# A change to a kernel

A Trainium2 kernel in Tile for eight cores. Each change is traced through the code before it is run; then its result is given, and at the end why.

## The inputs

From the reference program:

~~~python
D_MODEL = 1024
BATCH = 1
SEQ = 1024
DEPTH = 2
CHUNK = 64
N_A_LAYERS = DEPTH // 2
N_B_LAYERS = DEPTH - N_A_LAYERS
HEAD_DIM = 64
MEM_TOKENS = 256
MEM_HEADS = 4
MEM_WIDTH = MEM_HEADS * HEAD_DIM
MIX_WIDTH = D_MODEL
LRU_WIDTH = MIX_WIDTH - MEM_WIDTH
RG_BLOCKS = 8
RG_BLOCK_WIDTH = LRU_WIDTH // RG_BLOCKS
CONV_WIDTH = 4
RG_C = 8.0
SWA_HEADS = LRU_WIDTH // HEAD_DIM
SWA_KV_HEADS = 4
SWA_GROUP = SWA_HEADS // SWA_KV_HEADS
SWA_Q_WIDTH = SWA_HEADS * HEAD_DIM
SWA_KV_WIDTH = SWA_KV_HEADS * HEAD_DIM
WINDOW = 128
WINDOW_CHUNKS = WINDOW // CHUNK
BAND = WINDOW_CHUNKS * CHUNK
D_FF = 4 * D_MODEL
N_BUCKETS = 32
MAX_DISTANCE = 128
EPS = 1e-6
NEG_INF = -1e30
kernel_name = 'yoco_rglru_swa_sink_hybrid'
~~~

The reference program's inputs, by name, type and shape, before any split over the cores:

~~~text
x: bfloat16 [1, 1024, 1024]
mem: bfloat16 [1, 256, 1024]
mem_norm_g: bfloat16 [1024]
mix_norm_g: bfloat16 [2, 1024]
mlp_norm_g: bfloat16 [2, 1024]
w_mem_kv: bfloat16 [2, 1024, 512]
w_out: bfloat16 [2, 1024, 1024]
w1: bfloat16 [2, 1024, 4096]
w2: bfloat16 [2, 4096, 1024]
a_w_in: bfloat16 [1, 1024, 1792]
a_conv_w: bfloat16 [1, 4, 768]
a_conv_b: bfloat16 [1, 768]
a_gx_w: bfloat16 [1, 8, 96, 96]
a_gx_b: bfloat16 [1, 768]
a_ga_w: bfloat16 [1, 8, 96, 96]
a_ga_b: bfloat16 [1, 768]
a_lambda: bfloat16 [1, 768]
kv_norm_g: bfloat16 [1024]
w_kv_shared: bfloat16 [1024, 512]
b_w_in: bfloat16 [1, 1024, 1024]
b_sinks: bfloat16 [1, 12]
rel_bias: bfloat16 [32, 12]
final_norm_g: bfloat16 [1024]
~~~

## The kernel

This version passes the check below. Parts that the changes do not touch are left out, as marked.

~~~python
import numpy as np
from concourse import mybir, bass
from concourse.libnrt import PhysicalAddress, get_dma_mask_from_physical, logical_to_physical_core_id
from concourse.masks import make_identity
BF = mybir.dt.bfloat16
F16 = mybir.dt.float16
F32 = mybir.dt.float32
AF = mybir.ActivationFunctionType
ALU = mybir.AluOpType
AX = mybir.AxisListType
ENG = mybir.EngineType
ARS = AF.Abs_reciprocal_sqrt
D = 1024
EPS = 1e-6
FI = 256.0
def input_shard_spec():
    return {
        "w1": (None, None, "hbm"),
        "w2": (None, "hbm", None),
        "w_mem_kv": ("core_a", None, ("core_b", "hbm")),
    }
def _buckets(rel):
    n = -rel
    half = 16
    ret = (n < 0).astype(np.int32) * half
    n = np.abs(n)
    large = 8 + (np.log(np.maximum(n, 1) / 8) / np.log(128 / 8) * 8).astype(np.int32)
    large = np.minimum(large, half - 1)
    return ret + np.where(n < 8, n, large)
def _phys(arm, r):
    lg = arm.logical
    return logical_to_physical_core_id(lg - lg % 8 + r, arm.node_id_4, trn_type="TRN2")
def _mask(arm, a, b):
    return get_dma_mask_from_physical(_phys(arm, a), _phys(arm, b))
def _send(cc, arm, dst, src, sem, target):
    pr = _phys(arm, target)
    pa = PhysicalAddress.from_phys(pr)
    m = get_dma_mask_from_physical(arm.pa.phys, pr)
    cc.remote_dma(dst, src, remote_sem=sem, pid=pa.pnc, routing_id=pa.rid, dma_engine_mask=m)
def _inc(arm, a, b):
    return bin(_mask(arm, a, b)).count("1")
def kernel(tc, ins, outs):
    nc = tc.nc
    V, S, T, G, SP = nc.vector, nc.scalar, nc.tensor, nc.gpsimd, nc.sync
    mtab = np.zeros((8, 16), np.float32)
    for r in range(8):
        mtab[r, :8] = np.arange(8) < r
        mtab[r, 8] = r > 0
        mtab[r, 9] = -8e30 if r == 0 else 0.0
    oh = np.zeros((32, 192), np.float32)
    bk = _buckets(np.arange(191) - 127)
    oh[bk, np.arange(191)] = 8.0
    mtab_d = nc.inline_tensor(mtab, name="mtab")
    oh_d = nc.inline_tensor(oh, name="onehot")
    fd = nc.dram_tensor("fbias", [12, 192], BF)
    gath = nc.dram_tensor("gath", [8, 128, 1024], BF)
    with tc.sbuf_pool(name="c", bufs=1) as cp, tc.sbuf_pool(name="w", bufs=1) as wp, \
         tc.sbuf_pool(name="b", bufs=6) as bp, tc.sbuf_pool(name="m", bufs=1) as mp, \
         tc.psum_pool(name="ps", bufs=4) as pp, tc.psum_pool(name="acc", bufs=4) as ap_:
        def ps(shape, dt=F32):
            return pp.tile(shape, dt, name="ps", tag="ps")
        def acc(shape=(128, 4, 128)):
            return [ap_.tile(list(shape), F32, name="acc", tag="acc") for _ in range(2)]
        def big(shape, dt=F32, name="big"):
            return bp.tile(shape, dt, name=name, tag="big")
        ident = cp.tile([128, 128], F16, name="ident")
        identb = cp.tile([128, 128], BF, name="identb")
        identS = cp.tile([128, 128], F16, name="identS")
        onesb = cp.tile([128, 128], BF, name="onesb")
        jm = cp.tile([128, 128], BF, name="jm")
        swp = cp.tile([128, 128], F16, name="swp")
        dumm = cp.tile([1, 8], F32, name="dumm")
        kvs = cp.tile([128, 256], F16, name="kvs")
        kvg = cp.tile([128, 8, 256], F16, name="kvg")
        pk = cp.tile([128, 12], F32, name="pk")
        pkg = cp.tile([128, 8, 12], F32, name="pkg")
        hown = cp.tile([128, 9, 128], F16, name="hown")
        hoth = cp.tile([128, 9, 128], F16, name="hoth")
        psend = cp.tile([128, 1024], F16, name="psend")
        precv = cp.tile([128, 1024], F16, name="precv")
        ksend = cp.tile([128, 2, 64], F16, name="ksend")
        kh = cp.tile([128, 2, 64], F16, name="kh")
        vown = cp.tile([128, 256], F16, name="vown")
        vb0 = cp.tile([128, 256], F16, name="vb0")
        vr = cp.tile([64, 256], F16, name="vr")
        xown = cp.tile([128, 1024], BF, name="xown", tag="xown")
        xhal = big([3, 1024], BF, name="xhal")
        mt = cp.tile([128, 16], F32, name="mt")
        gr16 = cp.tile([16, 128], BF, name="gr16")
        grm = cp.tile([8, 128], BF, name="grm")
        gr = cp.tile([24, 128], BF, name="gr")
        cw30 = cp.tile([30, 128], BF, name="cw30")
        xrT = cp.tile([128, 6, 131], F16, name="xrT", tag="xrT")
        xcT = cp.tile([128, 6, 128], F16, name="xcT")
        dg = cp.tile([128, 6, 4, 128], BF, name="dg", tag="dg")
        gw = cp.tile([128, 2, 3, 2, 384], BF, name="gw", tag="gw")
        brow = cp.tile([6, 3, 128], BF, name="brow")
        bsel = cp.tile([6, 6, 128], BF, name="bsel")
        onesf = cp.tile([128, 128], F32, name="onesf")
        dgr = mp.tile([128, 128], F32, name="dgr", tag="KT")
        dgh = mp.tile([3, 4], F32, name="dgh")
        st0 = mp.tile([128, 2], F32, name="st0")
        memt = big([128, 2, 1024], BF, name="memt")
        rb = cp.tile([32, 12], BF, name="rb")
        skb = cp.tile([128, 12], BF, name="skb")
        ohf = cp.tile([32, 192], F32, name="ohf")
        ohs = cp.tile([32, 192], BF, name="ohs")
        fsb = cp.tile([12, 192], BF, name="fsb")
        wm = wp.tile([128, 8, 128], BF, name="wm")
        win = wp.tile([128, 8, 1792], BF, name="win", tag="win")
        wo = wp.tile([128, 8, 1024], BF, name="wo", tag="wo")
        gT = cp.tile([128, 48], F32, name="gT")
        gmix0, gmix1, gmem, gmlp0, gmlp1, gkv = (gT[:, 8 * i:8 * i + 8] for i in range(6))
        cwT = cp.tile([128, 30], F32, name="cwT")
        AA = cp.tile([128, 6, 9], F32, name="AA")
        HH = cp.tile([128, 6, 9], F32, name="HH")
        cs = cp.tile([128, 6], F32, name="cs")
        sk8 = cp.tile([128, 12], F32, name="sk8")
        aw = ins["a_w_in"][0].rearrange("(k p) c -> p k c", p=128)
        def table(func):
            S.activation(dumm[:, 4:5], dumm[:, 0:1], func)
        hist = []
        def sync_dep(inst, on, why):
            tc.add_manual_dep(inst.ins, on.ins.name, mybir.DependencyInfo(mybir.DependencyClass.Sync, mybir.DependencyReason.DATA), reason=why)
        def wdma(out, in_, depth=3, after=None):
            i = SP.dma_start(out=out, in_=in_)
            if len(hist) >= depth:
                sync_dep(i, hist[-depth], "bounded prefetch")
            if after is not None:
                sync_dep(i, after, "prefetch window")
            hist.append(i)
            return i
        def load_w1(l, qs, first=None):
            out = []
            for q in qs:
                t = wp.tile([128, 8, 512], BF, name="w1", tag=f"w1{q}")
                src = ins["w1"][l].rearrange("(k p) c -> p k c", p=128)
                for h in range(2):
                    wdma(t[:, :, h * 256:h * 256 + 256], src[:, :, q * 512 + h * 256:q * 512 + h * 256 + 256], after=first)
                    first = None
                out.append(t)
            return out
        def load_w2(l):
            out = []
            for q in range(4):
                t = wp.tile([128, 4, 1024], BF, name="w2", tag=f"w2{q}")
                for h in range(2):
                    r0_ = q * 512 + h * 256
                    wdma(t[:, 2 * h:2 * h + 2, :], ins["w2"][l, r0_:r0_ + 256, :].rearrange("(k p) c -> p k c", p=128))
                out.append(t)
            return out
        def transp(xn, idn, dt):
            t = ps([128, 8, 128], dt)
            for k in range(8):
                T.transpose(t[:, k, :], xn[:, k * 128:(k + 1) * 128], idn[:])
            return t
        def evac_g(dst, src, g, k0=0, n=8, dve=5):
            w = src.shape[2]
            V.tensor_tensor(dst[:, k0:k0 + dve, :], src[:, 0:dve, :], g[:, k0:k0 + dve].unsqueeze(2).to_broadcast([128, dve, w]), ALU.mult)
            for i in range(dve, n):
                S.activation(dst[:, k0 + i, :], src[:, i, :], AF.Copy, scale=g[:, k0 + i:k0 + i + 1])
        def evac_h(dst, A, g, i):
            for j in (0, 2):
                k = 4 * i + j
                V.tensor_tensor(dst[:, k:k + 2, :], A[i][:, j:j + 2, :], g[:, k:k + 2].unsqueeze(2).to_broadcast([128, 2, 128]), ALU.mult)
        def evac_T(dst, A, g):
            for i in range(2):
                evac_h(dst, A, g, i)
        def rstd_bcast(sq, w, tag):
            t = ps([128, w])
            for k in range(8):
                T.matmul(t[:], lhsT=onesb[:], rhs=sq[:, k, :], start=(k == 0), stop=(k == 7))
            r = mp.tile([128, w], F32, name="rb_", tag=tag)
            S.activation(r[:], t[:], ARS, scale=1.0 / D, bias=EPS)
            return r
        with tc.manual_schedule(), tc.collective(
                replica_groups=[list(range(8))],
                shared_outs=[kvg[:], pkg[:], hoth[:], precv[:], kh[:], vr[:], gath[1:8]], sems=15) as cc:
            s_kv, s_rg, s_h0, s_p0, s_hal, s_hv, s_h1, s_p1, *s_o = cc.sems
            V.memset(gw[:].rearrange("p a b c d -> p (a b c d)").bitcast(F32), 0.0)
            S.dma_start(out=cw30[24:30, :], in_=ins["a_lambda"][0].rearrange("(n c) -> n c", c=128))
            S.dma_start(out=cw30[0:24, :], in_=ins["a_conv_w"][0].rearrange("w (n c) -> (w n) c", c=128))
            S.dma_start(out=gr16[:], in_=ins["mix_norm_g"].rearrange("l (k p) -> (l k) p", p=128))
            SP.dma_start(out=win[:, 0:2, 768:1152], in_=aw[:, 0:2, 768:1152])
            pid = SP.partition_id()
            SP.dma_start(out=xown[:], in_=ins["x"][0, bass.ds(pid * 128, 128), :])
            pm = ((pid + 7) % 8)
            SP.dma_start(out=xhal[:], in_=ins["x"][0, bass.ds(pm * 128 + 125, 3), :])
            SP.dma_start(out=win[:, 2:8, 768:1152], in_=aw[:, 2:8, 768:1152])
            SP.dma_start(out=mt[:], in_=mtab_d[bass.ds(pid, 1), :].to_broadcast([128, 16]))
            def load_gate(j, wn, sel):
                src = ins[wn][0].rearrange("(g m) h k -> m h g k", g=2)
                for m, i, p0, p1, h0 in [((0, 0, 0, 96, 0), (1, 0, 96, 128, 0), (1, 1, 0, 64, 32), (2, 1, 64, 128, 0), (2, 2, 0, 32, 64), (3, 2, 32, 128, 0))[e] for e in sel]:
                    SP.dma_start(out=gw[p0:p1, j, i, :, 96 * m:96 * m + 96], in_=src[m, h0:h0 + p1 - p0, :, :])
            def load_bias(j, bn):
                SP.dma_start(out=brow[:, j, :], in_=ins[bn][0].rearrange("(n c) -> n c", c=128))
            SP.dma_start(out=win[:, :, 1152:1536], in_=aw[:, :, 1152:1536])
            load_bias(0, "a_conv_b")
            load_gate(0, "a_ga_w", range(3))
            SP.dma_start(out=memt[:], in_=ins["mem"][0].rearrange("(t p) d -> p t d", p=128))
            load_gate(0, "a_ga_w", range(3, 6))
            load_bias(1, "a_ga_b")
            load_bias(2, "a_gx_b")
            SP.dma_start(out=grm[:], in_=ins["mem_norm_g"].rearrange("(k p) -> k p", p=128))
            wdma(win[:, :, 0:384], aw[:, :, 0:384])
            load_gate(1, "a_gx_w", range(6))
            SP.dma_start(out=wm[:], in_=ins["w_mem_kv"][0].rearrange("(k p) c -> p k c", p=128))
            wdma(win[:, :, 384:768], aw[:, :, 384:768])
            SP.dma_start(out=gr[0:16, :], in_=ins["mlp_norm_g"].rearrange("l (k p) -> (l k) p", p=128))
            SP.dma_start(out=gr[16:24, :], in_=ins["kv_norm_g"].rearrange("(k p) -> k p", p=128))
            SP.dma_start(out=win[:, :, 1536:1792], in_=aw[:, :, 1536:1792])
            SP.dma_start(out=rb[:], in_=ins["rel_bias"][:, :])
            SP.dma_start(out=skb[:], in_=ins["b_sinks"][0:1, :].to_broadcast([128, 12]))
            SP.dma_start(out=ohf[:], in_=oh_d[:, :])
            def load_wo(h, **kw):
                wdma(wo[:, 2 * h:2 * h + 2, :], ins["w_out"][0, 256 * h:256 * h + 256, :].rearrange("(k p) c -> p k c", p=128), depth=2, **kw)
            load_wo(0)
            load_wo(1)
# ... lines 219 to 224 left out
            V.memset(onesf[:], 1.0)
            table(ARS)
            wps = ap_.tile([128, 512], F32, name="acc", tag="acc")
            def warm(n):
                for _ in range(n):
                    T.matmul(wps[:, 0:128], lhsT=identb[:], rhs=identb[:], start=True, stop=True)
# ... lines 231 to 241 left out
            hT0 = cp.tile([128, 8, 131], F16, name="hT0", tag="hT0")
            t = transp(xown, identb, BF)
            th = ps([128, 8, 4], BF)
            for k in range(8):
                T.transpose(th[:, k, 0:3], xhal[:, k * 128:(k + 1) * 128], identb[0:3, 0:3])
            S.activation(psend[:], xown[:], AF.Square, accum_out=st0[:, 0:1])
            S.activation(st0[:, 0:1], st0[:, 0:1], ARS, scale=1.0 / D, bias=EPS)
            S.activation(precv[0:3, :], xhal[:], AF.Square, accum_out=st0[0:3, 1:2])
            S.activation(st0[0:3, 1:2], st0[0:3, 1:2], ARS, scale=1.0 / D, bias=EPS)
            V.tensor_tensor(hT0[:, 0:4, 3:131], t[:, 0:4, :], gmix0[:, 0:4].unsqueeze(2).to_broadcast([128, 4, 128]), ALU.mult)
            V.tensor_tensor(hT0[:, :, 0:3], th[:, :, 0:3], gmix0.unsqueeze(2).to_broadcast([128, 8, 3]), ALU.mult)
            V.tensor_tensor(hT0[:, 4:8, 3:131], t[:, 4:8, :], gmix0[:, 4:8].unsqueeze(2).to_broadcast([128, 4, 128]), ALU.mult)
            V.tensor_scalar(dgr[:], ident[:], st0[:, 0:1], None, ALU.mult)
            V.tensor_scalar(dgh[:, 0:3], ident[0:3, 0:3], st0[0:3, 1:2], mt[0:3, 8:9], ALU.mult, ALU.mult)
            S.activation(cs[:], cwT[:, 24:30], AF.Softplus, scale=-1.0)
            table(ARS)
            V.tensor_scalar(cs[:], cs[:], -4.0, None, ALU.mult)
            def xr_bank(b0):
                t = ps([128, 3, 131])
                for kk in (range(4), range(4, 8)):
                    for i in range(3):
                        c = 768 + (b0 + i) * 128
                        for k in kk:
                            T.matmul(t[:, i, :], lhsT=win[:, k, c:c + 128], rhs=hT0[:, k, :], start=(k == 0 and i == 0), stop=(k == 7), skip_group_check=True)
                return t
            t0_ = xr_bank(0)
# ... lines 268 to 270 left out
            r0 = mp.tile([128, 131], F32, name="r0", tag="KS")
            V.tensor_copy(r0[:], tr[:, 0:131])
            warm(5)
            t1_ = xr_bank(3)
            for b0, t in ((0, t0_), (3, t1_)):
                V.tensor_tensor(xrT[:, b0:b0 + 3, :], t[:], r0[:].unsqueeze(1).to_broadcast([128, 3, 131]), ALU.mult)
            h0n = mp.tile([128, 8, 128], F16, name="h0n", tag="h0n")
            G.tensor_tensor(h0n[:], hT0[:, :, 3:131], r0[:, 3:131].unsqueeze(1).to_broadcast([128, 8, 128]), ALU.mult)
            G.memset(AA[:], 0.0)
            G.memset(HH[:], 0.0)
            G.memset(kh[:], 0.0)
            G.memset(vr[:], 0.0)
            mnT = big([128, 8, 256], F16, name="mnT")
            dgm = mp.tile([128, 2, 128], F16, name="dgm", tag="vm")
            ssm_ = mp.tile([128, 2], F32, name="ssm_")
            for i in range(2):
                S.activation(mnT[:].rearrange("p a b -> p (a b)")[:, 1024 * i:1024 * i + 1024], memt[:, i, :], AF.Square, accum_out=ssm_[:, i:i + 1])
            S.activation(ssm_[:], ssm_[:], ARS, scale=1.0 / D, bias=EPS)
            table(AF.Tanh)
            H = [slice(0, 3), slice(3, 6)]
            for hf in range(2):
                t = ps([128, 3, 128])
# ... lines 293 to 297 left out
            for i in range(2):
                V.tensor_scalar(dgm[:, i, :], ident[:], ssm_[:, i:i + 1], None, ALU.mult)
            tx = mp.tile([128, 6, 128], F16, name="tx", tag="tx")
            z = big([128, 6, 128], F32, name="z")
            a = big([128, 6, 128], F32, name="a")
            v = big([128, 6, 128], F32, name="v")
            e2 = mp.tile([128, 6, 128], F16, name="e2", tag="e2")
            b = mp.tile([128, 6, 128], F16, name="b", tag="bb")
            hl = mp.tile([128, 6, 128], F16, name="hl", tag="hl")
            gl = mp.tile([128, 6, 128], F16, name="gl", tag="gl")
            yh = mp.tile([128, 6, 128], F16, name="yh", tag="yh")
            ya = mp.tile([128, 6, 128], F16, name="ya", tag="ya")
            yc = mp.tile([128, 6, 128], F16, name="yc", tag="yc")
            def gates(j, hf):
                tg = ps([128, 3, 128])
                T.matmul(tg[:], lhsT=brow[:, 1 + j, :], rhs=bsel[:, H[hf], :], start=True, stop=False, skip_group_check=True)
                for o in range(3):
                    src = (0, 1) if o == 0 else (0, 1, 2) if o == 1 else (1, 2)
                    for i in src:
                        T.matmul(tg[:, o, :], lhsT=gw[:, j, i, hf, o * 128:o * 128 + 128], rhs=xcT[:, 3 * hf + i, :], start=False, stop=(i == src[-1]), skip_group_check=True)
                return tg
            zs = mp.tile([128, 6], F32, name="zs")
            tg0 = [gates(0, hf) for hf in range(2)]
            wmg = mp.tile([128, 8, 128], F16, name="wmg", tag="yc")
            tgm = ap_.tile([128, 8], BF, name="acc", tag="acc")
            T.transpose(tgm[:], grm[:], identb[0:8, 0:8])
            tm = {}
            for i in range(2):
                for q in range(2):
                    tq = tm[i, q] = ap_.tile([128, 4, 128], F32, name="acc", tag="acc")
# ... lines 328 to 331 left out
            def gate_mm(hf):
                tq = ps([128, 3, 128])
                for i in range(3):
                    c = (hf * 3 + i) * 128
                    for k in range(8):
                        T.matmul(tq[:, i, :], lhsT=win[:, k, c:c + 128], rhs=h0n[:, k, :], start=(k == 0), stop=(k == 7))
                return tq
            tgt = [gate_mm(0)]
            for hf in range(2):
                S.activation(z[:, H[hf], :], tg0[hf][:], AF.Tanh, scale=0.5)
                for n in range(3 * hf, 3 * hf + 3):
                    V.scalar_tensor_tensor(z[:, n, :], z[:, n, :], 1.0, cs[:, n:n + 1].to_broadcast([128, 128]), ALU.add, ALU.mult, accum_out=zs[:, n:n + 1])
# ... lines 344 to 351 left out
            def tgate(hf):
                V.scalar_tensor_tensor(tx[:, H[hf], :], tx[:, H[hf], :], 1.0, xcT[:, H[hf], :], ALU.add, ALU.mult)
            def vmul(hf):
                V.scalar_tensor_tensor(v[:, H[hf], :], e2[:, H[hf], :], 1.0, v[:, H[hf], :], ALU.add, ALU.mult)
            def mevac(eng, i, q):
                eng(mnT[:, 4 * q:4 * q + 4, i * 128:(i + 1) * 128], tm[i, q][:])
# ... lines 358 to 371 left out
            tkv = ap_.tile([128, 256], F32, name="acc", tag="acc")
# ... lines 373 to 396 left out
            qm = mp.tile([128, 2, 128], F16, name="qm", tag="qm")
# ... lines 398 to 402 left out
            table(AF.Exp)
            cc.wait_inc(s_rg, inc, acquire=[pkg[:]])
            cc.wait_inc(s_kv, inc1, acquire=[kvg[:]])
            def mem_values(l):
                vm = mp.tile([128, 2, 2, 128], F16, name="vm", tag="vm")
                t = ps([128, 2, 2, 128], F16)
                for i in range(2):
                    for c in range(2):
                        T.transpose(t[:, i, c, :], kvg[:, 4 * l + 2 + c, i * 128:(i + 1) * 128], ident[:])
                S.copy(vm[:], t[:])
                return vm
            def mem_scores(l, qm):
                sb = [ap_.tile([128, 2, 256], F32, name="acc", tag="acc") for _ in range(2)]
                for h in range(4):
                    o = 64 * (h % 2)
                    T.matmul(sb[h % 2][:, h // 2, :], lhsT=qm[o:o + 64, h // 2, :], rhs=kvg[o:o + 64, 4 * l + h // 2, :], start=True, stop=True)
                return sb
            def mem_soft(sb, os=(0, 1), st=None):
                if st is None:
                    mx = mp.tile([128, 2, 2], F32, name="mx", tag="mx")
                    sm = mp.tile([128, 2, 2], F32, name="sm", tag="sm")
                    pe = mp.tile([128, 4, 256], F16, name="pe", tag="h0n")
# ... lines 425 to 433 left out
            def mem_norm(pe, sm, o, eng=V):
                V.reciprocal(sm[:, o, :], sm[:, o, :])
                for c in range(2):
                    eng.tensor_scalar(pe[:, 2 * c + o, :], pe[:, 2 * c + o, :], sm[:, o, c:c + 1], None, ALU.mult)
            def mem_T(pe, pT, o, pool, eng):
                t = pool.tile([128, 2, 2, 128], F16, name="acc", tag="acc") if pool else ps([128, 2, 2, 128], F16)
                for c in range(2):
                    for i in range(2):
                        T.transpose(t[:, c, i, :], pe[:, 2 * c + o, i * 128:(i + 1) * 128], ident[:])
                eng(pT[:, 2 * o:2 * o + 2], t[:])
            def mem_pv(pT, vm, pool):
                ymT = mp.tile([128, 2, 128], F16, name="ymT", tag="ymT")
                t = pool.tile([128, 2, 128], F32, name="acc", tag="acc") if pool else ps([128, 2, 128])
                for q, h in enumerate((0, 2, 1, 3)):
                    o = 64 * (h % 2)
                    for i in range(2):
                        T.matmul(t[o:o + 64, h // 2, :], lhsT=vm[:, i, h // 2, o:o + 64], rhs=pT[:, q, i, :], start=(i == 0), stop=(i == 1), skip_group_check=True)
                return ymT, t
# ... lines 452 to 456 left out
            def warm2(n):
                t = ps([128, 128])
                for _ in range(n):
                    T.matmul(t[:], lhsT=identb[:], rhs=identb[:], start=True, stop=True)
            def w_out0(n, rhs, ds, stop=False):
                for d in ds:
                    T.matmul(A[d // 4][:, d % 4, :], lhsT=wo[:, n, d * 128:d * 128 + 128], rhs=rhs, start=False, stop=stop, skip_group_check=True)
            pT = mp.tile([128, 4, 2, 128], F16, name="pT", tag="ac")
            A = acc()
            for d in range(8):
                T.matmul(A[d // 4][:, d % 4, :], lhsT=xown[:, d * 128:d * 128 + 128], rhs=identb[:], start=(d % 4 == 0), stop=False, skip_group_check=True)
            def rescan(ns):
                for n in ns:
                    V.tensor_tensor_scan(ya[:, n, :], a[:, n, :], b[:, n, :], HH[:, n, 8:9], ALU.mult, ALU.add)
            def gated(hf):
                V.tensor_tensor(yh[:, H[hf], :], ya[:, H[hf], :], gl[:, H[hf], :], ALU.mult)
# ... lines 473 to 486 left out
            for c in range(2):
                S.activation(pe[:, 2 * c, :], pe[:, 2 * c, :], AF.Copy, scale=sm[:, 0, c:c + 1])
            mem_norm(pe, sm, 1)
            mem_T(pe, pT, 0, None, S.copy)
            w_out0(3, yh[:, 3, :], range(8))
            mem_T(pe, pT, 1, None, V.tensor_copy)
            w_out0(4, yh[:, 4, :], range(8))
            ymT, t = mem_pv(pT, vm, None)
            V.tensor_copy(ymT[:], t[:])
            w_out0(5, yh[:, 5, :], range(8))
            table(ARS)
            for i in range(2):
                for c in range(2):
                    w_out0(6 + c, ymT[:, c, :], range(4 * i, 4 * i + 4), stop=(c == 1))
            def mlp(l, A, g, w1, w2, s_h, s_p, last):
                evac_T(hown, A, g)
                xh = mp.tile([128, 8, 128], F16, name="xh", tag=("tx", "e2")[l])
                sq = mp.tile([128, 8, 128], BF, name="sq", tag="sq")
                for i in range(2):
                    S.activation(sq[:, 4 * i:4 * i + 4, :], A[i][:], AF.Square)
                def up_q(src, q, ks, t=None):
                    if t is None:
                        t = ps([128, 4, 128])
                    for k, i in [(k, i) for h in (0, 2) for k in ks for i in (h, h + 1)]:
                        T.matmul(t[:, i, :], lhsT=w1[q][:, k, i * 128:(i + 1) * 128], rhs=src[:, k, :], start=(k == 0 and i == 0), stop=(k == 7), skip_group_check=True)
                    return t
                def relu_q(src, f, q, t):
                    rl = mp.tile([128, 4, 128], F16, name="rl", tag="rl", bufs=2)
                    S.activation(rl[:], t[:], AF.Relu, scale=0.25)
                    V.tensor_tensor(rl[:], rl[:], src[:, 8, :].unsqueeze(1).to_broadcast([128, 4, 128]), ALU.mult)
                    V.tensor_tensor(f[:, 4 * q:4 * q + 4, :], rl[:], rl[:], ALU.mult)
                t0 = up_q(hown, 0, range(4))
                up_q(hown, 0, range(4, 8), t0)
                r = rstd_bcast(sq, 128, "rm")
                V.tensor_scalar(hown[:, 8, :], r[:], 0.25, None, ALU.mult)
                for arm in tc.SwitchCoreId([ENG.Pool], n=128):
                    _send(cc, arm, hoth[:], hown[:], s_h, (arm.logical % 8) ^ 1)
                cc.wait_inc(s_h, 16, acquire=[hoth[:]])
                S.copy(xh[:, 0:4, :], A[0][:])
                V.tensor_copy(xh[:, 4:8, :], A[1][:])
                fown = big([128, 16, 128], F16, name="fown")
                foth = big([128, 16, 128], F16, name="foth")
                relu_q(hown, fown, 0, t0)
                if l == 0:
                    V.tensor_scalar(sk8[:], skb[:], -1.0, None, ALU.mult)
                    V.tensor_copy(ohs[:], ohf[:])
                    vm1.append(mem_values(1))
                order = ((0, 1), (0, 2), (0, 3), (1, 0), (1, 1), (1, 2), (1, 3))
                for o, q in order:
                    src, f = (hoth, foth) if o else (hown, fown)
                    relu_q(src, f, q, up_q(src, q, range(8)))
                if l == 0:
                    t = ps([12, 192])
# ... lines 540 to 542 left out
                def down(f, B, i, js=range(16)):
                    for j in js:
                        if last:
                            T.matmul(B[i][:].rearrange("p a b -> p (a b)"), lhsT=f[:, j, :], rhs=w2[j // 4][:, j % 4, i * 512:i * 512 + 512],
                                     start=(f is foth and j == 0), stop=(f is foth and j == 15), skip_group_check=True)
                        else:
                            for d in range(4):
                                c = (4 * i + d) * 128
                                T.matmul(B[i][:, d, :], lhsT=w2[j // 4][:, j % 4, c:c + 128], rhs=f[:, j, :],
                                         start=(f is foth and j == 0 and d == 0), stop=(f is foth and j == 15), skip_group_check=True)
                B = acc()
                for i in range(2):
                    down(foth, B, i)
                    if i == 0:
                        S.copy(psend[:, 0:512], B[0][:].rearrange("p a b -> p (a b)"))
                    else:
                        V.tensor_copy(psend[:, 512:1024], B[1][:].rearrange("p a b -> p (a b)"))
                for arm in tc.SwitchCoreId([ENG.Pool], n=128):
                    _send(cc, arm, precv[:], psend[:], s_p, (arm.logical % 8) ^ 1)
                cc.wait_inc(s_p, 16, acquire=[precv[:]])
                if last:
                    C = [ap_.tile([128, w], F32, name="acc", tag="acc") for w in (512, 256, 256)]
                    c0 = (0, 512, 768)
                    def own(i, js):
                        w = C[i].shape[1]
                        for j in js:
                            T.matmul(C[i][:], lhsT=fown[:, j, :], rhs=w2[j // 4][:, j % 4, c0[i]:c0[i] + w], start=False, stop=False, skip_group_check=True)
                    def theirs(i):
                        w = C[i].shape[1]
                        T.matmul(C[i][:], lhsT=ident[:], rhs=precv[:, c0[i]:c0[i] + w], start=False, stop=True, skip_group_check=True)
                    for i in range(3):
                        for d in range(C[i].shape[1] // 128):
                            T.matmul(C[i][:, d * 128:d * 128 + 128], lhsT=xh[:, c0[i] // 128 + d, :], rhs=identS[:], start=(d == 0), stop=False, skip_group_check=True)
                    own(0, range(16))
                    own(1, range(8))
# ... lines 578 to 584 left out
                C = acc()
                def theirs(i):
                    T.matmul(C[i][:].rearrange("p a b -> p (a b)"), lhsT=ident[:], rhs=precv[:, i * 512:i * 512 + 512], start=False, stop=True, skip_group_check=True)
                for i in range(2):
                    T.matmul(C[i][:], lhsT=identS[:], rhs=xh[:, 4 * i:4 * i + 4, :], start=True, stop=False, skip_group_check=True)
                    down(fown, C, i, range(8))
                    if i == 0:
# ... lines 592 to 594 left out
                theirs(1)
                return C
            vm1 = []
            win1 = wp.tile([128, 8, 1536], BF, name="win1", tag="win")
            for h in range(3):
                c0, c1 = ((1024, 1536), (0, 512), (512, 1024))[h]
                src = ins["w_kv_shared"] if h == 0 else ins["b_w_in"][0][:, c0:c1]
                wdma(win1[:, :, c0:c1], src.rearrange("(k p) c -> p k c", p=128))
            tp = cp.tile([128, 12, 128], BF, name="tp", tag="gw")
            wo1 = wp.tile([128, 8, 1024], BF, name="wo1", tag="wo")
            def load_wo1(h):
                wdma(wo1[:, 2 * h:2 * h + 2, :], ins["w_out"][1, 256 * h:256 * h + 256, :].rearrange("(k p) c -> p k c", p=128), depth=2)
            def load_bias_table():
                SP.dma_start(out=fd[:, :], in_=fsb[:])
                load_wo1(0)
                for h in range(2):
                    SP.dma_start(out=tp[64 * h:64 * h + 64], in_=bass.AP(fd, 0, ap=[[1, 64], [192, 12], [1, 128]]))
                for h in range(1, 4):
                    load_wo1(h)
            A = mlp(0, A, gmlp0, w1, w2, s_h0, s_p0, False)
            fng = cp.tile([128, 1024], BF, name="fng", tag="xrT")
            G.memset(jm[:], 0.0)
            G.affine_select(out=jm[:, 0:64], in_=jm[:, 0:64], compare_op=ALU.not_equal, fill=1.0, base=-63, pattern=[[1, 64]], channel_multiplier=1)
            G.affine_select(out=jm[:, 64:128], in_=jm[:, 64:128], compare_op=ALU.not_equal, fill=1.0, base=64 - 191, pattern=[[1, 64]], channel_multiplier=1)
            G.tensor_scalar(tp[0:64, :, 0:64], tp[0:64, :, 0:64], mt[0:64, 9:10], None, ALU.add)
            hkv = mp.tile([128, 8, 128], F16, name="hkv", tag="hl")
            hT1 = mp.tile([128, 8, 128], F16, name="hT1", tag="ac")
            sq = mp.tile([128, 8, 128], BF, name="sq", tag="sq")
            x2h = mp.tile([128, 8, 128], F16, name="x2h", tag="bb")
            def gmul(dst, g, i):
                k = slice(4 * i, 4 * i + 4)
                V.tensor_tensor(dst[:, k, :], x2h[:, k, :], g[:, k].unsqueeze(2).to_broadcast([128, 4, 128]), ALU.mult)
            for i in range(2):
                k = slice(4 * i, 4 * i + 4)
                S.activation(x2h[:, k, :], A[i][:], AF.Copy, scale=FI)
                S.activation(sq[:, k, :], x2h[:, k, :], AF.Square)
                gmul(hkv, gkv, i)
                gmul(hT1, gmix1, i)
            KT = mp.tile([128, 2, 192], F16, name="KT", tag="KT")
            tk = ps([128, 2, 128])
            def kproj(ks):
                for k in ks:
                    for p in range(2):
                        T.matmul(tk[:, p, :], lhsT=win1[:, k, 1024 + p * 128:1152 + p * 128], rhs=hkv[:, k, :], start=(k == 0 and p == 0), stop=(k == 7), skip_group_check=True)
            def vproj(ks):
                for k in ks:
                    T.matmul(tv[:], lhsT=hkv[:, k, :], rhs=win1[:, k, 1280:1536], start=(k == 0), stop=(k == 7), skip_group_check=True)
# ... lines 642 to 652 left out
            r1 = mp.tile([128, 129], F32, name="r1", tag="rm")
            S.activation(r1[:], t[:], ARS, scale=1.0 / D, bias=EPS)
            rc = r1[:, 128:129]
            def rb_(n):
                return r1[:, 0:128].unsqueeze(1).to_broadcast([128, n, 128])
            ksi = V.tensor_tensor(ksend[:], tk[:, :, 64:128], r1[:, 64:128].unsqueeze(1).to_broadcast([128, 2, 64]), ALU.mult)
            V.tensor_tensor(KT[:, :, 64:192], tk[:], rb_(2), ALU.mult)
            table(AF.Exp)
            def send_next(dst, src, sem, tile):
                for arm in tc.SwitchCoreId([ENG.Pool], n=256):
                    rk = arm.logical % 8
                    if rk < 7:
                        _send(cc, arm, dst, src, sem, rk + 1)
                    if rk > 0:
                        cc.wait_inc(sem, _inc(arm, rk - 1, rk), acquire=[tile])
            send_next(kh[:], ksend[:], s_hal, kh[:])
            w1b = load_w1(1, (0, 1), first=ksi)
            qm = mp.tile([128, 2, 128], F16, name="qm", tag="qm")
            qT = mp.tile([128, 6, 128], F16, name="qT", tag="ya")
            def q_bank(p, js, t=None):
                t = t or ps([128, 3, 128])
                for j in js:
                    for k in range(8):
                        T.matmul(t[:, j, :], lhsT=win1[:, k, (3 * p + j) * 128:(3 * p + j) * 128 + 128], rhs=hT1[:, k, :], start=(k == 0 and j == 0), stop=(k == 7), skip_group_check=True)
                return t
# ... lines 678 to 684 left out
            KS = mp.tile([128, 2, 192], F16, name="KS", tag="KS")
            pT = mp.tile([128, 4, 2, 128], F16, name="pT", tag="sq")
# ... lines 687 to 697 left out
            PP = cp.tile([128, 2, 12, 128], F16, name="PP", tag="dg")
            P, PT = PP[:, 0], PP[:, 1]
            nm = mp.tile([128, 12], F32, name="nm")
            ssm = mp.tile([128, 12], F32, name="ssm")
            es = mp.tile([128, 12], F32, name="es")
            yT = mp.tile([128, 6, 128], F16, name="yT", tag="yc")
            def hsl(bk):
                h0 = (bk // 2) * 6 + bk % 2
                return h0, slice(h0, h0 + 5, 2)
            def swa_scores(bk):
                par = bk % 2
                h0, hs = hsl(bk)
                o = 64 * par
                sb = ps([128, 3, 128])
                T.matmul(sb[:], lhsT=jm[:], rhs=tp[:, hs, :], start=True, stop=False, skip_group_check=True)
                for j in range(3):
                    h = h0 + 2 * j
                    g = h // 3
                    kt = KT if g % 2 == par else KS
                    for c in range(2):
                        T.matmul(sb[64 * c:64 * c + 64, j, :], lhsT=qT[o:o + 64, h // 2, 64 * c:64 * c + 64], rhs=kt[o:o + 64, g // 2, 64 * c:64 * c + 128],
                                 start=False, stop=(j == 2), skip_group_check=True)
                return sb
            def swa_max(bk, sb):
                h0, hs = hsl(bk)
                V.tensor_reduce(nm[:, hs], sb[:], axis=AX.X, op=ALU.max)
                V.scalar_tensor_tensor(nm[:, hs], nm[:, hs], -0.125, sk8[:, hs], ALU.mult, ALU.min)
                (V if bk > 1 else G).tensor_tensor(es[:, hs], nm[:, hs], sk8[:, hs], ALU.subtract)
            def swa_exp(bk, sb):
                h0, hs = hsl(bk)
                for j in range(3):
                    h = h0 + 2 * j
                    S.activation(P[:, h, :], sb[:, j, :], AF.Exp, scale=0.125, bias=nm[:, h:h + 1], accum_out=ssm[:, h:h + 1])
                S.activation(es[:, hs], es[:, hs], AF.Exp)
            def swa_sum(bk):
                h0, hs = hsl(bk)
                V.tensor_tensor(ssm[:, hs], ssm[:, hs], es[:, hs], ALU.add)
                V.reciprocal(ssm[:, hs], ssm[:, hs])
            def swa_norm(bk):
                h0, hs = hsl(bk)
                eng = (G, G, V, None)[bk]
                for j in range(3):
                    h = h0 + 2 * j
                    if eng is None:
                        S.activation(P[:, h, :], P[:, h, :], AF.Copy, scale=ssm[:, h:h + 1])
                    else:
                        eng.tensor_scalar(P[:, h, :], P[:, h, :], ssm[:, h:h + 1], None, ALU.mult)
            def swa_trans(bk):
                h0, hs = hsl(bk)
                t = ps([128, 3, 128], F16)
                for j in range(3):
                    T.transpose(t[:, j, :], P[:, h0 + 2 * j, :], ident[:])
                (S.copy if bk == 3 else V.tensor_copy)(PT[:, hs, :], t[:])
            def swa_pv(p):
                t = ps([128, 3, 128])
                for g in (2 * p, 2 * p + 1):
                    for c in range(2):
                        vv = vb0 if c == 0 else vown
                        for h, n in ((3 * g, 2), (3 * g + 1, 1)):
                            o = 64 * (h % 2)
                            j = h // 2 - 3 * p
                            T.matmul(t[o:o + 64, j:j + n, 64 * c:64 * c + 64], lhsT=vv[:, 64 * g:64 * g + 64], rhs=PT[:, h:h + 2 * n - 1:2, 64 * c:64 * c + 64],
                                     start=True, stop=True, skip_group_check=True)
                if p == 0:
                    V.tensor_copy(yT[:, 0:3, :], t[:])
                else:
                    V.tensor_copy(yT[:, 3:6, :], t[:])
            sc = [swa_scores(i) for i in range(2)]
            swa_max(0, sc[0])
            swa_exp(0, sc[0])
            q_bank(1, (1, 2), tq1)
            tv = ps([128, 256])
            vproj(range(8))
            swa_max(1, sc[1])
            mem_norm(pe, sm, 0)
            V.tensor_tensor(qT[:, 3:6, :], tq1[:], rb_(3), ALU.mult)
            swa_exp(1, sc[1])
            voi = S.activation(vown[:], tv[:], AF.Copy, scale=rc)
            send_next(vr[:], vown[64:128, :], s_hv, vr[:])
            w1b += load_w1(1, (2, 3), first=voi)
            w2b = load_w2(1)
            wdma(fng[:], ins["final_norm_g"].rearrange("(o d) -> o d", o=1).to_broadcast([128, 1024]))
            swa_sum(0)
            swa_norm(0)
            mem_norm(pe, sm, 1)
            mem_T(pe, pT, 0, ap_, V.tensor_copy)
            sc.append(swa_scores(2))
            swa_max(2, sc[2])
            swa_exp(2, sc[2])
            swa_sum(1)
            swa_norm(1)
            mem_T(pe, pT, 1, ap_, V.tensor_copy)
            t = ps([128, 256])
            T.matmul(t[64:128, :], lhsT=ident[0:64, 0:64], rhs=vown[0:64, :], start=True, stop=True)
            S.copy(vb0[64:128, :], t[64:128, :])
            sc.append(swa_scores(3))
# ... lines 794 to 798 left out
            A = acc()
            for i in range(2):
                T.matmul(A[i][:], lhsT=ident[:], rhs=x2h[:, 4 * i:4 * i + 4, :], start=True, stop=False, skip_group_check=True)
            def w_out1(n, y, ds, stop=False):
                for d in ds:
                    T.matmul(A[d // 4][:, d % 4, :], lhsT=wo1[:, n, d * 128:d * 128 + 128], rhs=y, start=False, stop=stop, skip_group_check=True)
            w_out1(6, ymT[:, 0, :], range(8))
            G.tensor_copy(vb0[0:64, :], vr[:])
            swa_sum(2)
            swa_norm(2)
            swa_trans(1)
            w_out1(7, ymT[:, 1, :], range(8))
            swa_pv(0)
            swa_sum(3)
            swa_norm(3)
            swa_trans(2)
            w_out1(0, yT[:, 0, :], range(8))
            swa_trans(3)
            w_out1(1, yT[:, 1, :], range(8))
            table(ARS)
            swa_pv(1)
            w_out1(2, yT[:, 2, :], range(8))
            for i in range(2):
                for n in range(3, 6):
                    w_out1(n, yT[:, n, :], range(4 * i, 4 * i + 4), stop=(n == 5))
            A = mlp(1, A, gmlp1, w1b, w2b, s_h1, s_p1, True)
            oown = cp.tile([128, 1024], BF, name="oown", tag="xown")
            fs = mp.tile([128, 4], F32, name="fs")
            fj = mp.tile([128, 512], F16, name="fj", tag="tx")
            xg = big([128, 768], F32, name="xg")
            F = [A[i][:] for i in range(3)]
            S.activation(fj[:], F[0], AF.Square, scale=FI, accum_out=fs[:, 0:1])
            V.tensor_scalar(fs[:, 0:1], fs[:, 0:1], 1.0 / D / FI / FI, EPS / FI / FI, ALU.mult, ALU.add)
            V.tensor_tensor(xg[:, 0:512], F[0], fng[:, 0:512], ALU.mult)
            S.activation(fj[:, 0:256], F[1], AF.Square, scale=FI, accum_out=fs[:, 1:2])
            V.scalar_tensor_tensor(fs[:, 3:4], fs[:, 1:2], 1.0 / D / FI / FI, fs[:, 0:1], ALU.mult, ALU.add)
            V.tensor_tensor(xg[:, 512:768], F[1], fng[:, 512:768], ALU.mult)
            S.activation(fj[:, 0:256], F[2], AF.Square, scale=FI, accum_out=fs[:, 1:2])
            S.activation(fs[:, 2:3], fs[:, 1:2], ARS, scale=1.0 / D / FI / FI, bias=fs[:, 3:4])
            rn = fs[:, 2:3]
            S.activation(oown[:, 0:384], xg[:, 0:384], AF.Copy, scale=rn)
            G.tensor_scalar(oown[:, 384:512], xg[:, 384:512], rn, None, ALU.mult)
            V.scalar_tensor_tensor(oown[:, 768:1024], F[2], rn, fng[:, 768:1024], ALU.mult, ALU.mult)
            V.tensor_scalar(oown[:, 512:768], xg[:, 512:768], rn, None, ALU.mult)
            for arm in tc.SwitchCoreId([ENG.Pool], n=256):
                rk = arm.logical % 8
                if rk:
                    _send(cc, arm, gath[rk], oown[:], s_o[rk - 1], 0)
                else:
                    for q in range(1, 8):
                        cc.wait_inc(s_o[q - 1], _inc(arm, q, 0), acquire=[gath[q]])
        o = outs[0].rearrange("b (r p) f -> (b r) p f", p=128)
        with tc.If(pid == 0):
            SP.dma_start(out=o[0][:, 0:512], in_=oown[:, 0:512])
            for q in range(1, 8):
                SP.dma_start(out=o[q], in_=gath[q])
            SP.dma_start(out=o[0][:, 512:1024], in_=oown[:, 512:1024])
~~~

## The check

Each version is built for the chip and then run in the instruction-level simulator with its race detector on. The run must end, and the outputs must be finite and agree with the reference within bounds. A version can fail by a data race, a semaphore race, a deadlock, NaN or inf, wrong values, a read of memory that it has not written, or a refusal by the build. The simulator fills memory that was never written with NaN and refuses most reads of bytes that still belong to an earlier tile. Tile gives a tile its slot at its first write; tiles of one tag take their slots in the order in which the code first writes them, while other ready work may be reordered; a deadlock over slots is found when the kernel is built.

## Change 1, to the kernel above

~~~diff
--- before.py
+++ after.py
@@ -53,7 +53,6 @@
     mtab_d = nc.inline_tensor(mtab, name="mtab")
     oh_d = nc.inline_tensor(oh, name="onehot")
     fd = nc.dram_tensor("fbias", [12, 192], BF)
-    gath = nc.dram_tensor("gath", [8, 128, 1024], BF)
     with tc.sbuf_pool(name="c", bufs=1) as cp, tc.sbuf_pool(name="w", bufs=1) as wp, \
          tc.sbuf_pool(name="b", bufs=6) as bp, tc.sbuf_pool(name="m", bufs=1) as mp, \
          tc.psum_pool(name="ps", bufs=4) as pp, tc.psum_pool(name="acc", bufs=4) as ap_:
@@ -83,6 +82,8 @@
         vown = cp.tile([128, 256], F16, name="vown")
         vb0 = cp.tile([128, 256], F16, name="vb0")
         vr = cp.tile([64, 256], F16, name="vr")
+        rdy = cp.tile([128, 1], F32, name="rdy")
+        rdyg = cp.tile([128, 8, 1], F32, name="rdyg")
         xown = cp.tile([128, 1024], BF, name="xown", tag="xown")
         xhal = big([3, 1024], BF, name="xhal")
         mt = cp.tile([128, 16], F32, name="mt")
@@ -175,8 +176,8 @@
             return r
         with tc.manual_schedule(), tc.collective(
                 replica_groups=[list(range(8))],
-                shared_outs=[kvg[:], pkg[:], hoth[:], precv[:], kh[:], vr[:], gath[1:8]], sems=15) as cc:
-            s_kv, s_rg, s_h0, s_p0, s_hal, s_hv, s_h1, s_p1, *s_o = cc.sems
+                shared_outs=[kvg[:], pkg[:], hoth[:], precv[:], kh[:], vr[:], wo[:], rdyg[:]], sems=16) as cc:
+            s_kv, s_rg, s_h0, s_p0, s_hal, s_hv, s_rdy, s_h1, s_p1, *s_o = cc.sems
             V.memset(gw[:].rearrange("p a b c d -> p (a b c d)").bitcast(F32), 0.0)
             S.dma_start(out=cw30[24:30, :], in_=ins["a_lambda"][0].rearrange("(n c) -> n c", c=128))
             S.dma_start(out=cw30[0:24, :], in_=ins["a_conv_w"][0].rearrange("w (n c) -> (w n) c", c=128))
@@ -524,6 +525,10 @@
                 cc.wait_inc(s_h, 16, acquire=[hoth[:]])
                 S.copy(xh[:, 0:4, :], A[0][:])
                 V.tensor_copy(xh[:, 4:8, :], A[1][:])
+                if last:
+                    V.tensor_copy(rdy[:], xh[:, 7, 0:1])
+                    inc_r = cc.remote_dma_broadcast_einops(rdyg[:], rdy[:], remote_sem=s_rdy, repeat="R p f -> S p R f")
+                    cc.wait_inc(s_rdy, inc_r, acquire=[rdyg[:]])
                 fown = big([128, 16, 128], F16, name="fown")
                 foth = big([128, 16, 128], F16, name="foth")
                 relu_q(hown, fown, 0, t0)
@@ -601,7 +606,7 @@
                 src = ins["w_kv_shared"] if h == 0 else ins["b_w_in"][0][:, c0:c1]
                 wdma(win1[:, :, c0:c1], src.rearrange("(k p) c -> p k c", p=128))
             tp = cp.tile([128, 12, 128], BF, name="tp", tag="gw")
-            wo1 = wp.tile([128, 8, 1024], BF, name="wo1", tag="wo")
+            wo1 = wo
             def load_wo1(h):
                 wdma(wo1[:, 2 * h:2 * h + 2, :], ins["w_out"][1, 256 * h:256 * h + 256, :].rearrange("(k p) c -> p k c", p=128), depth=2)
             def load_bias_table():
@@ -773,12 +778,12 @@
             V.tensor_tensor(qT[:, 3:6, :], tq1[:], rb_(3), ALU.mult)
             swa_exp(1, sc[1])
             voi = S.activation(vown[:], tv[:], AF.Copy, scale=rc)
-            send_next(vr[:], vown[64:128, :], s_hv, vr[:])
             w1b += load_w1(1, (2, 3), first=voi)
             w2b = load_w2(1)
             wdma(fng[:], ins["final_norm_g"].rearrange("(o d) -> o d", o=1).to_broadcast([128, 1024]))
             swa_sum(0)
             swa_norm(0)
+            send_next(vr[:], vown[64:128, :], s_hv, vr[:])
             mem_norm(pe, sm, 1)
             mem_T(pe, pT, 0, ap_, V.tensor_copy)
             sc.append(swa_scores(2))
@@ -808,9 +813,9 @@
             swa_norm(2)
             swa_trans(1)
             w_out1(7, ymT[:, 1, :], range(8))
-            swa_pv(0)
             swa_sum(3)
             swa_norm(3)
+            swa_pv(0)
             swa_trans(2)
             w_out1(0, yT[:, 0, :], range(8))
             swa_trans(3)
@@ -822,34 +827,38 @@
                 for n in range(3, 6):
                     w_out1(n, yT[:, n, :], range(4 * i, 4 * i + 4), stop=(n == 5))
             A = mlp(1, A, gmlp1, w1b, w2b, s_h1, s_p1, True)
-            oown = cp.tile([128, 1024], BF, name="oown", tag="xown")
+            N = 1032
             fs = mp.tile([128, 4], F32, name="fs")
             fj = mp.tile([128, 512], F16, name="fj", tag="tx")
-            xg = big([128, 768], F32, name="xg")
+            xg = big([128, N], F16, name="xg")
+            rn = xg[:, 1024:1026].bitcast(F32)
             F = [A[i][:] for i in range(3)]
+            V.tensor_copy(fs[:, 3:4], rdyg[:, 0, :])
             S.activation(fj[:], F[0], AF.Square, scale=FI, accum_out=fs[:, 0:1])
+            V.tensor_tensor(xg[:, 0:512], F[0], fng[:, 0:512], ALU.mult)
             V.tensor_scalar(fs[:, 0:1], fs[:, 0:1], 1.0 / D / FI / FI, EPS / FI / FI, ALU.mult, ALU.add)
-            V.tensor_tensor(xg[:, 0:512], F[0], fng[:, 0:512], ALU.mult)
             S.activation(fj[:, 0:256], F[1], AF.Square, scale=FI, accum_out=fs[:, 1:2])
+            V.tensor_tensor(xg[:, 512:768], F[1], fng[:, 512:768], ALU.mult)
             V.scalar_tensor_tensor(fs[:, 3:4], fs[:, 1:2], 1.0 / D / FI / FI, fs[:, 0:1], ALU.mult, ALU.add)
-            V.tensor_tensor(xg[:, 512:768], F[1], fng[:, 512:768], ALU.mult)
             S.activation(fj[:, 0:256], F[2], AF.Square, scale=FI, accum_out=fs[:, 1:2])
-            S.activation(fs[:, 2:3], fs[:, 1:2], ARS, scale=1.0 / D / FI / FI, bias=fs[:, 3:4])
-            rn = fs[:, 2:3]
-            S.activation(oown[:, 0:384], xg[:, 0:384], AF.Copy, scale=rn)
-            G.tensor_scalar(oown[:, 384:512], xg[:, 384:512], rn, None, ALU.mult)
-            V.scalar_tensor_tensor(oown[:, 768:1024], F[2], rn, fng[:, 768:1024], ALU.mult, ALU.mult)
-            V.tensor_scalar(oown[:, 512:768], xg[:, 512:768], rn, None, ALU.mult)
+            S.activation(rn, fs[:, 1:2], ARS, scale=1.0 / D / FI / FI, bias=fs[:, 3:4])
+            V.tensor_tensor(xg[:, 768:1024], F[2], fng[:, 768:1024], ALU.mult)
+            wof = wo[:].rearrange("p a b -> p (a b)").bitcast(F16)
+            pieces = ((0, 512), (512, 768), (768, 1026))
             for arm in tc.SwitchCoreId([ENG.Pool], n=256):
                 rk = arm.logical % 8
                 if rk:
-                    _send(cc, arm, gath[rk], oown[:], s_o[rk - 1], 0)
+                    o0 = (rk - 1) * N
+                    for c0, c1 in pieces:
+                        _send(cc, arm, wof[:, o0 + c0:o0 + c1], xg[:, c0:c1], s_o[rk - 1], 0)
                 else:
                     for q in range(1, 8):
-                        cc.wait_inc(s_o[q - 1], _inc(arm, q, 0), acquire=[gath[q]])
+                        cc.wait_inc(s_o[q - 1], len(pieces) * _inc(arm, q, 0), acquire=[wof[:, (q - 1) * N:(q - 1) * N + 1026]])
+            ob = wp.tile([128, 8, 1024], BF, name="ob", tag="win")
+            for q in range(8):
+                src = wof[:, (q - 1) * N:(q - 1) * N + 1026] if q else xg[:, 0:1026]
+                V.tensor_scalar(ob[:, q, :], src[:, 0:1024], src[:, 1024:1026].bitcast(F32), None, ALU.mult)
         o = outs[0].rearrange("b (r p) f -> (b r) p f", p=128)
         with tc.If(pid == 0):
-            SP.dma_start(out=o[0][:, 0:512], in_=oown[:, 0:512])
-            for q in range(1, 8):
-                SP.dma_start(out=o[q], in_=gath[q])
-            SP.dma_start(out=o[0][:, 512:1024], in_=oown[:, 512:1024])
+            for q in range(8):
+                SP.dma_start(out=o[q], in_=ob[:, q, :])
~~~

### Trace

1. Diff in order.
- The DRAM tensor `gath` goes.
- `rdy` [128,1] F32 and `rdyg` [128,8,1] F32 are added.
- `shared_outs` gains `wo[:]` and `rdyg[:]`; sems go from 15 to 16, with `s_rdy` seventh.
- `mlp` with `last` gains a broadcast of `rdy` and a wait on `s_rdy`.
- `wo1 = wo` replaces a second tile of tag "wo".
- `send_next(vr…)` moves behind `swa_norm(0)`; `swa_pv(0)` moves behind `swa_norm(3)`.
- The tail: `xg` becomes F16 [128,1032] with `rn` inside it, three sends go per rank into `wof` on core 0, and `ob` (tag "win") takes the normalised output.

2. Semaphore unpacking. Names before `*s_o`: s_kv, s_rg, s_h0, s_p0, s_hal, s_hv, s_rdy, s_h1, s_p1, which is 9. 16 − 9 = 7 remain, so `s_o[0]`..`s_o[6]` serve ranks 1..7. The count fits `s_o[rk - 1]`.

3. `gath` removed: is any use left? The send, the waits, the shared list and the output DMA all lose it. `oown` also has no reader left; the outputs come from `ob`.

4. `wo1 = wo`: can `load_wo1` overwrite layer 0 weights still being read? `load_wo1` is traced from inside or after `mlp(0, …)`, and every printed `w_out0` is traced before that call. The DMA now writes the same tile that those matmuls read, so Tile records a write-after-read edge instead of a tile release. The exact call of `load_bias_table` is in left-out lines of mlp. The reads `w_out1(n…)`, n = 0..7, follow the loads as reads of the same bytes. The alias is ordered.

5. Remote writes into core 0's `wo`: could rank 7 land a piece while core 0 still runs `w_out1`? Core 0's chain is this. The last matmuls are `w_out1(n, …, range(4 * i, 4 * i + 4), stop=(n == 5))` for i = 1, into A[1]. `V.tensor_copy(xh[:, 4:8, :], A[1][:])` reads A[1]; then `V.tensor_copy(rdy[:], xh[:, 7, 0:1])` reads element 7 of that copy. The Trainium skill's TensorE page states that matmuls start and complete in program order, so the A[0] half and the earlier n are finished too. The broadcast reads `rdy`, hence follows. Rank 7 waits `cc.wait_inc(s_rdy, inc_r, acquire=[rdyg[:]])` for the full count, which includes core 0's share. That orders the tensor engine's reads before any send that follows the wait.

6. Does each send really follow that wait? On the sender, `V.tensor_copy(fs[:, 3:4], rdyg[:, 0, :])` reads the acquired bytes, and later `V.scalar_tensor_tensor(fs[:, 3:4], …)` overwrites the same column; its result feeds `rn`. Piece (0,512) reads only `xg[:, 0:512]`, whose writer comes behind the `rdyg` copy on the in-order vector queue. Piece (768,1026) also needs `rn`. The wait also stands before these sends in the traced order. Closed twice over.

7. Who writes `rdyg`? Only the eight broadcasts; slot 0 comes from core 0. The string "R p f -> S p R f" gives p R f = [128,8,1], the layout of `rdyg`. The other broadcasts that would show the idiom are left out, so their spelling is not compared. `rdy` is written in full by the F16 to F32 copy. The value reaching `fs[:, 3:4]` is overwritten before use, so it cannot alter the result.

8. Can the new all-core wait lock? Each core sends hown, waits `s_h`, then broadcasts and waits. The broadcast needs V's copies of A[1], traced before any use of `hoth`. No core needs another's later step to reach its broadcast. It ends.

9. Moved `send_next(vr…)`. GpSimd now runs `swa_norm(0)` first, needing `ssm` from `swa_sum(0)`, whose inputs are bank 0 scores and `es`; none reads `vr`. Each arm still sends before it waits. `G.tensor_copy(vb0[0:64, :], vr[:])` stays after. Moved `swa_pv(0)`: it reads heads 0..5, banks 0 and 1; `swa_trans(1)` precedes it, while the call of `swa_trans(0)` lies in left-out lines. `swa_sum(3)` and `swa_norm(3)` allocate no PSUM, so the "ps" order stays pv(0), trans(2). Nothing waits backwards.

10. Geometry in `wof`: 8·1024 = 8192 halves. Rank 1 writes 0..1025, rank 4 writes 3096..4121, rank 7 starts at 6·1032 = 6192 and ends at 7217. All are disjoint and inside 8192. The pieces 0..511, 512..767, 768..1025 tile 1026 columns. `rn` sits at byte 2048 of a slot with stride 2064 bytes, a multiple of 4, so the F32 view is aligned as the Trainium skill's SBUF page requires. Columns 1026..1031 of `xg` are unwritten, but neither a send nor `xg[:, 0:1026]` reads them.

11. `s_o` counts: three sends each raise the semaphore by `_inc(arm, q, 0)`, and the wait asks `len(pieces)` times that, the whole total. The DMA page warns that an intermediate count does not say which bytes landed; only the total is waited on here, so the shared semaphore is harmless. The acquire range per q equals the range read into `ob`.

12. `ob` loop on the other ranks: they read their own `wof`, which on them holds w_out[1] in bf16 bits. Every column was written by `load_wo1`, rows h = 0..3 covering k = 0..7, so nothing is unwritten. Are the bits NaN as F16? An F16 exponent of all ones needs 0x7C00 and up in magnitude, a bf16 near 1e36; weights are far below. The fp32 scalar from two bf16 words takes the upper word's exponent and stays finite. Those ranks store nothing, by `tc.If(pid == 0)`.

13. `ob` under tag "win": `win`, `win1`, `ob` in order of first write; the last `win1` readers are projections before `mlp(1…)`. 16384 bytes fit `win`'s 28672. `xg` needs 2064 bytes in a "big" slot whose tiles reach 4096. The pool "c" grows by two tiny tiles and loses no slot.

14. Precision and legality. `F` holds x/256, since the statistics use `scale=FI`. F16 near 0.004 keeps 11 bits, and its subnormal step 6e-8 becomes about 1.5e-5 in x. `rn` is about 256·rstd, so the product has the right scale. PSUM F32 times bf16 into F16 SBUF on V is one PSUM input; no accumulator is narrowed. The pointer scalar is F32 [128,1].

15. Weighing: no fault found. The riskiest access is the remote write into core 0's `wo`, closed by `cc.wait_inc(s_rdy, inc_r, acquire=[rdyg[:]])` behind the `rdy` copy of A[1]. The left-out lines and the acceptance of `wo` as a shared output remain as doubt. Forecast: the version passes.

Verdict before the run: it passes the check (chance of passing: 79 in 100).

### Result

The version produced NaN or inf.

~~~text
concourse.bass_interp.WorkerFailure: Worker process crashed during simulation: 4 (exit code 1), 5 (exit code 1), 6 (exit code 1), 7 (exit code 1), 8 (exit code 1)
Worker 4 raised bass_rust.NonfiniteError: xg_3676 has 5 nan elements, 0.015140503875968991%
(The other workers' errors are in this exception's `raised`, and on stderr.)
~~~

## Trying a fix

The message, from worker 4, reports 5 NaN elements in `xg_3676`, a share of 0.0151405 %. That makes 33024 elements, 128 rows by 258 columns: the piece (768, 1026). Its last two columns are the halves of the fp32 `rn`, yet `_send` reads them as F16. The low half holds mantissa bits, and about one pattern in 32 has an all-ones F16 exponent: about 4 of 128 rows, where 5 are reported. The activation writes a good `rn`; the change's F16 send of its bytes sets the fault off. A repair must move the same bytes under a dtype in which every word is finite. An F32 view does so: `rn` is one word, and a pair of finite F16 values never has an all-ones fp32 exponent. Both ends take it.

~~~diff
--- before.py
+++ after.py
@@ -851,5 +851,5 @@
                     o0 = (rk - 1) * N
                     for c0, c1 in pieces:
-                        _send(cc, arm, wof[:, o0 + c0:o0 + c1], xg[:, c0:c1], s_o[rk - 1], 0)
+                        _send(cc, arm, wof[:, o0 + c0:o0 + c1].bitcast(F32), xg[:, c0:c1].bitcast(F32), s_o[rk - 1], 0)
                 else:
                     for q in range(1, 8):
~~~

Piece bounds and `N` are even, so every F32 view starts on 4 bytes and keeps its bytes; the three sends and their counts stay. An upper F16 half of at most 0x7BFF lies below 0x7F80, so no pair reads as NaN or inf. The `ob` loop already reads the scalar as F32. What remains is a fault hidden behind the stop: a race on `wo`, the reads of `wof` on other ranks, or F16 rounding. None shows in the printed code. Chance of passing: 86 in 100.

The patched version passed the check.

The run confirms that F32 views at both ends of all three sends pass the check; the patched version was not run on a chip. The same bytes travel, so the patch quiets the check, gives up nothing and adds no order. "A repair must move the same bytes" is too strong: a separate F32 tile for the scale would also do. The run does not show which of the new views were needed.

## Why change 1 failed

The deciding rule comes from the message: the simulator judges a view's elements in the view's dtype and raises `NonfiniteError`. Before the change `rn` stayed in the F32 tile `fs`, and the sends of the tail moved only finished BF values from `oown`.

On a chip the send copies bytes between F16 views without a cast, and core 0 reads them only through `src[:, 1024:1026].bitcast(F32)`, so only the checker objects.

The trace in hindsight. Step 10 went wrong. It examined "`rn` sits at byte 2048" for alignment and unwritten columns, but never asked what those bytes are as F16. Step 12 asked the NaN question for the weight bits in `wof`, yet not for the sender's own `xg`. The printed `xg = big([128, N], F16, name="xg")` with its `.bitcast(F32)`, together with the F16 send of those bytes, was enough to make a NaN in the sent F16 view very probable before the run.

Steps 5 and 6 also rest partly on a false claim, that `cc.wait_inc(s_rdy, …)` orders every send that follows it. By default it declares a count and holds later accesses to `rdyg`; it does not hold every send that follows it. Step 6's other reason stands: `V.tensor_copy(fs[:, 3:4], rdyg[:, 0, :])` reads an acquired buffer ahead of the writers of `xg` on the Vector queue. So "Closed twice over" should read once. Step 15 repeats the claim when it calls the write into `wo` closed by that `cc.wait_inc`; the `rdyg` copy is what closes it. Steps 8 and 9 likewise count such declarations as waits that a core performs in sequence; their conclusion that nothing locks is unaffected, and the patched version, which keeps this order, passed.

To carry over. When a change moves bytes under a float dtype other than the one they were written in, such as an F32 value under an F16 view, ask what each element decodes to in that view, because the simulator checks finiteness in the view's dtype even where only bytes are copied.
